# A change to a kernel

A Trainium2 kernel in raw Bass. Each change is traced through the code before it is run; then its result is given, and at the end why.

## The inputs

From the reference program:

~~~python
D_MODEL = 1024
BATCH = 1
SEQ = 128
DEPTH = 1
DEC_BATCH = 1
DEC_SEQ = 1024
PAST_LEN = 256
GRID_W = 64
D_SSM = 512
D_POOL = 256
D_CONV = 256
D_MIX = D_SSM + D_POOL + D_CONV
D_IN = D_SSM + D_POOL + 2 * D_CONV
SSM_GROUP = 16
N_SSM_GROUPS = D_SSM // SSM_GROUP
SSM_STATE = 64
POOL_WINDOWS = (2, 4, 8, 16)
N_POOL_GROUPS = len(POOL_WINDOWS)
POOL_GROUP = D_POOL // N_POOL_GROUPS
CONV_WIDTH = 31
D_FF = int(math.ceil(8 * D_MODEL / 3 / 256)) * 256
EPS = 1e-6
F32 = jnp.float32
kernel_name = 'hybrid_s5_pool_conformer_diffusion_step'
~~~

The reference program's inputs, by name, type and shape:

~~~text
x_prompt: float32 [1, 128, 1024]
x_sample: float32 [1, 1024, 1024]
state_ssm_re: float32 [1, 1, 2, 32, 64]
state_ssm_im: float32 [1, 1, 2, 32, 64]
c: float32 [1, 1024]
c_ctx: float32 [1024]
ada_w: float32 [1, 1024, 6144]
ada_b: float32 [1, 6144]
norm1_g: float32 [1, 1024]
w_in: float32 [1, 1024, 1280]
ssm_lam_re: float32 [1, 2, 32, 64]
ssm_lam_im: float32 [1, 2, 32, 64]
ssm_log_dt: float32 [1, 2, 32]
ssm_b_re: float32 [1, 2, 32, 64, 16]
ssm_b_im: float32 [1, 2, 32, 64, 16]
ssm_c_re: float32 [1, 2, 32, 16, 64]
ssm_c_im: float32 [1, 2, 32, 16, 64]
ssm_d: float32 [1, 512]
ssm_w_glu: float32 [1, 512, 512]
ssm_b_glu: float32 [1, 512]
pool_w: float32 [1, 4, 64, 64]
pool_scale: float32 [1, 256]
conv_dw_w: float32 [1, 31, 256]
conv_dw_b: float32 [1, 256]
conv_ln_g: float32 [1, 256]
conv_ln_b: float32 [1, 256]
w_out: float32 [1, 1024, 1024]
norm2_g: float32 [1, 1024]
ffn_w1: float32 [1, 1024, 2816]
ffn_w3: float32 [1, 1024, 2816]
ffn_w2: float32 [1, 2816, 1024]
final_g: float32 [1024]
~~~

## The kernel

This version passes the check below. Parts that the changes do not touch are left out, as marked.

~~~python
from contextlib import ExitStack
import numpy as np
import concourse.bass as bass
from concourse import mybir
F32 = mybir.dt.float32
F32R = mybir.dt.float32r
ACT = mybir.ActivationFunctionType
ALU = mybir.AluOpType
P = 128
D = 1024
KT = D // P
LAT, CTX = 1024, 128
T = LAT + CTX
NB, BW = 3, 384
NT = T // P
# ... lines 16 to 18 left out
EPS = 1e-6
CH = 8
G, NS, HD = 32, 64, 16
Q = G
NPAIR = G // 2
LC, CC = LAT // CH, CTX // CH
UC = LC + 1 + CC
# ... lines 26 to 31 stand in the diff
TP1 = 6.28125
TP2 = float(np.float32(TWO_PI - TP1))
TP3 = float(TWO_PI - TP1 - np.float32(TWO_PI - TP1))
ROUND = 12582912.0
V_N1, V_N2, V_GB, V_PS, V_CB, V_LG, V_LB, V_CX, V_CC = 0, 8, 16, 20, 22, 24, 26, 28, 36
# ... lines 37 to 40 left out
VO = LAT + PAD + CTX
VCTX = LAT + PAD
PZ = 8
PL = PZ + LAT + PZ + CTX + PZ
def view(t, off, dims, p0=0, n=P):
    full = t[:]
    ps = full.ap[0][0]
    return bass.AP(tensor=full.tensor, offset=full.offset + p0 * ps + off, ap=[[ps, n]] + [list(d) for d in dims])
def dview(ap, off, dims):
    return bass.AP(tensor=ap.tensor, offset=ap.offset + off, ap=[list(d) for d in dims])
def build(nc, A, O):
    ctx = ExitStack()
    def at(name, shape, off, dt=F32):
        n = int(np.prod(shape[1:])) * 4
        assert off % 32 == 0 and off + n <= LIMIT, (name, off + n)
        return nc.alloc_sbuf_tensor_at(name, shape, dt, offset=off)
    LIMIT = 229368
    O_NT = 16512
    O_WB = O_NT + 2 * KT * T * 4
    O_UZ = O_WB + 2 * Q * P * 4
    O_ST = O_UZ + 18560
    O_WS = O_ST + 2 * Q * SLOTS * 4
    O_BC = O_WS + 24576
# ... lines 64 to 70 left out
    ident = const("ident", [P, P])
# ... lines 72 to 74 left out
    NPV = VR + 2 * TAPS + 5 * Q
    pv = const("pv", [P, NPV])
    dcol = const("dcol", [32, NPAIR])
    condT = const("condT", [P, KT, 32])
    modc = const("modc", [P, 48, 2])
    gsc = const("gsc", [P, 2, KT, 2])
    O_POW = cur[0]
    powr = const("powr", [P, NPOW, Q])
    powi = const("powi", [P, NPOW, Q])
    a8i = const("a8i", [P, 2, Q])
    ss = const("ss", [P, 2 * NT])
    rstd = const("rstd", [P, NT])
    ss2 = const("ss2", [P, 2 * NT])
    rstd2 = const("rstd2", [P, NT])
    var = const("var", [P, NT])
    var2 = const("var2", [P, NT])
    edge = const("edge", [P, 34])
    scT = const("scT", [P, 3, 2, Q])
    dsel = const("dsel", [32, NPAIR, HD])
# ... lines 94 to 103 stand in the diff
    wbt = [[at(f"wbt{s}{r}", [P, 4, P], o + 2048 * (2 * s + r)) for r in range(2)] for s in range(2)]
    o += 8192
    NC = NPOW * HD
# ... lines 107 to 129 left out
    wst = [at(f"wst{i}", [P, KT, P], O_WS + 4096 * i) for i in range(2)]
    w_hi = [at(f"w_hi{i}", [P, KT, P], O_WS + 8192 + 8192 * i, F32R) for i in range(2)]
    w_lo = [at(f"w_lo{i}", [P, KT, P], O_WS + 12288 + 8192 * i, F32R) for i in range(2)]
    ad0 = [at(f"ad0{i}", [P, 2048], O_WS + 8192 + 8192 * i) for i in range(2)]
    bb = at("bb", [P, 2, Q, HD], O_BC)
    cc = at("cc", [P, 2, Q, HD], O_BC + 4096)
    bblk = at("bblk", [P, 2, Q, 32], O_BC + 8192)
# ... lines 137 to 141 left out
    wpool = at("wpool", [P, 2, P], O_WB + 28416)
# ... lines 143 to 198 left out
    def sem(name):
        if name not in sems:
            sems[name] = nc.alloc_semaphore(name)
        return sems[name]
# ... lines 203 to 205 left out
    XG = [range(0, 4), range(4, 8), range(8, 9)]
    def x_tile(i):
        return dview(A["x_sample"], i * P * D, [[D, P], [1, D]]) if i < 8 else dview(A["x_prompt"], 0, [[D, P], [1, D]])
# ... lines 209 to 214 stand in the diff
        c2 = c - 6 if c >= 6 else c
# ... lines 216 to 220 left out
    def y_out(sp, i):
        sp.wait_ge(sem("y_made"), i + 1)
        dst = dview(O[1], i * P * D, [[D, P], [1, D]]) if i < 8 else dview(O[0], 0, [[D, P], [1, D]])
        sp.dma_start(dst, xe[i % 3][:, :]).then_inc(sem(f"tile_out{i % 3}"), 16)
# ... lines 225 to 235 stand in the diff
                             dview(A["ada_b"], a * 2048 + q * 512, [[0, 32], [1, 512]])).then_inc(sem(f"ada_bias{a}_in"), 16)
        def ada_in(slots, n):
            a, k = n // KT, n % KT
            sp.dma_start(slots[k % 2][:, :],
# ... lines 240 to 245 stand in the diff
            sp.dma_start(rows[r0:r0 + n, :], dview(A[name], 0, [[P, n], [1, P]])).then_inc(sem("vectors_in"), 16)
        sp.dma_start(rtap[:, :], dview(A["conv_dw_w"], 0, [[P, 2 * TAPS], [1, P]])).then_inc(sem("vectors_in"), 16)
        for i, name in enumerate(("ssm_lam_re", "ssm_lam_im", "state_ssm_re", "state_ssm_im")):
# ... lines 249 to 260 stand in the diff
            else:
# ... lines 262 to 281 stand in the diff
                sp.wait_ge(sem("zero_column"), 2)
# ... lines 283 to 286 left out
                    sp.wait_ge(sem("v_done"), 8 * (i - 1))
# ... lines 288 to 294 stand in the diff
        sp.wait_ge(sem("z_done"), 30)
# ... lines 296 to 298 left out
        for a in (1, 2):
# ... lines 300 to 302 left out
            for n in range(KT * a, KT * a + KT):
                if n >= KT + 2:
                    sp.wait_ge(sem("ada_tile"), n - 1)
# ... lines 306 to 310 left out
        for s in range(CH):
            for par in range(2):
                sp.dma_start(view(toep, par * P, [[2 * P, NPAIR], [1, P]], 16 * s, 16),
                             dview(kb_dram, par * 16 * RK + (CH - 1 - s) * HD, [[RK, 16], [15 * HD, NPAIR], [1, P]])).then_inc(sem("toep_in"), 16)
        sp.dma_start(wo[0][:, :, :], dview(A["w_out"], 0, [[D, P], [P * D, 4], [1, D]])).then_inc(sem("wo0_in"), 16)
# ... lines 316 to 336 left out
        sp.dma_start(wglu[:, :, :], dview(A["ssm_w_glu"], 0, [[512, P], [P * 512, 4], [1, 512]])).then_inc(sem("wglu_in"), 16)
        sp.dma_start(wo[1][:, :, :], dview(A["w_out"], 512 * D, [[D, P], [P * D, 4], [1, D]])).then_inc(sem("wo1_in"), 16)
        sp.wait_ge(sem("conv_out"), 4)
        sp.dma_start(posc2[:, :], pos_cols2).then_inc(sem("posc2_in"), 16)
        def x2_out(i):
            sp.wait_ge(sem("x2_made"), 2 * (i + 1))
            sp.dma_start(dview(x2_dram, i * P * D, [[D, P], [1, D]]), xr[i % 3][:, :]).then_inc(sem(f"tile_out{i % 3}"), 16)
        for i in range(NT):
            if i >= 3:
                sp.wait_ge(sem(f"tile_out{i % 3}"), 16 * (i // 3))
                sp.wait_ge(sem("x2_normed"), i - 2)
# ... lines 348 to 359 stand in the diff
                sp.wait_ge(sem("piece_lo"), n - 2)
            dst = fst[c % 3][:, :]
            if w == "ffn_w2":
                src = A[w][0][bass.ds(tile * P, P), :]
            else:
                src = A[w][0].rearrange("(k p) n -> p k n", p=P)[:, :, bass.ds(tile * P, P)]
                dst = dst.rearrange("p (k n) -> p k n", n=P)
            sp.dma_start(dst, src).then_inc(sem(f"piece{c % 3}_in"), 16)
        def pieces_in(it, dynamic, last):
            n0 = 4 + 6 * it
# ... lines 370 to 383 left out
        sp.dma_start(fgb[:, :], dview(A["final_g"], 0, [[0, P], [1, D]])).then_inc(sem("final_g_in"), 16)
        for i in range(NT):
# ... lines 386 to 389 left out
            sp.dma_start(xe[i % 3][:, :], dview(x2_dram, i * P * D, [[D, P], [1, D]])).then_inc(sem(f"xr{i % 3}_in"), 16)
# ... lines 391 to 398 left out
    def _(pool):
        nc.gpsimd.memset(ident[:, :], 0.0).then_inc(sem("ident0"), 1)
        nc.gpsimd.memset(onesm[:, :], 1.0 / 256).then_inc(sem("ones"), 1)
        pool.wait_ge(sem("ident0"), 1)
        nc.gpsimd.affine_select(out=ident[:, :], in_=ident[:, :], compare_op=ALU.not_equal, fill=1.0,
                                base=0, pattern=[[-1, P]], channel_multiplier=1).then_inc(sem("ident"), 1)
# ... lines 405 to 416 stand in the diff
            step, base = (Q, 0) if d == 0 else (-Q, CH * Q)
            lr = view(powr, base + q0, [[1, 4], [step, NPOW], [0, HD]])
            li = view(powi, base + q0, [[1, 4], [step, NPOW], [0, HD]])
            cr = view(cc, q0 * HD, [[HD, 4], [0, NPOW], [1, HD]])
            ci = view(cc, (Q + q0) * HD, [[HD, 4], [0, NPOW], [1, HD]])
            def v3(t):
                return view(t, 0, [[NC, 4], [HD, NPOW], [1, HD]])
            if n >= 2:
                pool.wait_ge(sem(f"wc_out{n % 2}"), 32 * (n // 2))
            if n >= 1:
                pool.wait_ge(sem("wc_made"), 2 * n)
            nc.gpsimd.tensor_tensor(v3(slot[0]), lr, cr, ALU.mult).then_inc(sem("wc_terms"), 1)
            nc.gpsimd.tensor_tensor(v3(tmp[0]), li, ci, ALU.mult).then_inc(sem("wc_terms"), 1)
            nc.gpsimd.tensor_tensor(v3(slot[1]), lr, ci, ALU.mult).then_inc(sem("wc_terms"), 1)
            nc.gpsimd.tensor_tensor(v3(tmp[1]), li, cr, ALU.mult).then_inc(sem("wc_terms"), 1)
            pool.wait_ge(sem("wc_terms"), 4 * n + 2)
            nc.gpsimd.tensor_tensor(slot[0][:, :, :], slot[0][:, :, :], tmp[0][:, :, :], ALU.add).then_inc(sem("wc_made"), 1)
            pool.wait_ge(sem("wc_terms"), 4 * n + 4)
            nc.gpsimd.tensor_tensor(slot[1][:, :, :], slot[1][:, :, :], tmp[1][:, :, :], ALU.subtract).then_inc(sem("wc_made"), 1)
            pool.wait_ge(sem("wc_made"), 2 * n + 2)
# ... lines 437 to 475 stand in the diff
            ins.then_inc(sem("pool_step"), 1)
            pool.wait_ge(sem("pool_step"), n_pool[0])
        for j in range(2):
            pool.wait_ge(sem("z_evac"), NB * (5 + j))
            W0, W1 = (lambda a, b, p0=0, n=P: psum_w[p0:p0 + n, 0, a:b]), (lambda a, b, p0=0, n=P: psum_w[p0:p0 + n, 1, a:b])
            pstep(nc.gpsimd.tensor_tensor(W0(1, PL), pu[:, j, 0:PL - 1], pu[:, j, 1:PL], ALU.add))
# ... lines 482 to 487 left out
            for h, W in ((0, W0), (1, W1)):
                p0 = 64 * h
# ... lines 490 to 496 left out
            pool.sem_inc(sem("pooled"), 1)
        for j in range(2):
            pool.wait_ge(sem("z_evac"), NB * (9 + j))
            for a0, b0, n in ((PAD, 0, LAT), (PAD + LAT + PAD, LAT, CTX)):
                nc.gpsimd.tensor_tensor(vp[:, j, a0:a0 + n], vp[:, j, a0:a0 + n], sig[:, j, b0:b0 + n], ALU.mult).then_inc(sem("gated"), 1)
# ... lines 502 to 512 stand in the diff
            nc.gpsimd.tensor_tensor(lo, src, hi.bitcast(F32), ALU.subtract).then_inc(sem("piece_lo"), 1)
        def f_low(it, f):
            for n in range(NB):
                b = NB * f + n
                pool.wait_ge(sem("f_hi"), 2 * NB * it + b + 1)
                nc.gpsimd.tensor_tensor(f_lo[:, f, n * BW:(n + 1) * BW], fv[b % 2][:, :],
                                        f_hi[:, f, n * BW:(n + 1) * BW].bitcast(F32), ALU.subtract).then_inc(sem("f_lo"), 1)
        def lows(it, last):
            n0 = 4 + 6 * it
# ... lines 522 to 539 left out
    B = PS
# ... lines 541 to 545 left out
    def _(pe):
        mm, tr = nc.tensor.matmul, nc.tensor.transpose
        pe.wait_ge(sem("ident"), 1)
        pe.wait_ge(sem("vectors_in"), 240)
        pe.wait_ge(sem("dt_rows"), 1)
        tr(B[6][:, 0:VR], rows[:, :], ident[0:VR, 0:VR])
        tr(B[6][:, X_TAP:X_TAP + 2 * TAPS], rtap[:, :], ident[0:2 * TAPS, 0:2 * TAPS])
# ... lines 553 to 564 stand in the diff
                pe.wait_ge(sem(f"ada{k % 2}_in"), 16 * (n // 2 + 1))
# ... lines 566 to 584 stand in the diff
                if k == 0:
                    pe.wait_ge(sem("x_normed"), grp[-1] + 1)
# ... lines 587 to 603 stand in the diff
                    last = three(B[ZB[b]][:, 0:BW], w_hi[i % 2][:, k, :], w_lo[i % 2][:, k, :],
                                 nt_hi[:, k, b * BW:(b + 1) * BW], nt_lo[:, k, b * BW:(b + 1) * BW], k == 0, k == KT - 1)
                last.then_inc(sem("z_done"), 1)
# ... lines 607 to 615 left out
        def state_inputs(j):
            pe.wait_ge(sem(f"u{j}_in"), 128)
# ... lines 618 to 642 left out
        pe.wait_ge(sem("mod_evac"), 2)
        ada(2, ad1, B[0], B[1])
        pe.wait_ge(sem("bblk"), 2)
# ... lines 646 to 666 left out
        pe.wait_ge(sem("mod_evac"), 3)
# ... lines 668 to 687 left out
        for c in range(8):
# ... lines 689 to 693 left out
            for i in range(2):
                gp = 2 * c + i
                for par in range(2):
                    out = B[(2, 4)[c % 2] + par][:, UC * i:UC * i + UC]
                    p0 = 64 * par
# ... lines 699 to 719 left out
        for src, ready, done in ((cacc, "conv_made", "mean_done"), (lnw, "dev_squared", "var_done")):
# ... lines 721 to 748 left out
        for i in range(NT):
            for h in range(2):
                c = 2 * i + h
                if c >= 4:
                    pe.wait_ge(sem("x2_made"), c - 3)
                for k in range(KT):
                    src = yms if k < 4 else ymp
# ... lines 756 to 798 left out
        pe.wait_ge(sem("f_made"), 2 * NB * NFB)
        gate_rows(2, 2, B[0:4], "g2_rows")
    @block.scalar
    def _(act):
        A_ = nc.scalar.activation
        act.wait_ge(sem("pv_evac"), 2)
        for who, v in enumerate((V_CX, V_CC)):
            A_(condT[:, :, 16 * who:16 * who + 16], view(pv, v, [[1, KT], [0, 16]]), ACT.Silu).then_inc(sem("cond"), 1)
        A_(prm[:, 0, :], pv[:, X_DT:X_DT + Q], ACT.Exp).then_inc(sem("dt"), 1)
        act.wait_ge(sem("lam_dt"), 2)
        A_(prm[:, 3, :], prm[:, 1, :], ACT.Exp).then_inc(sem("polar"), 1)
# ... lines 810 to 849 stand in the diff
                    act.wait_ge(sem("h_split"), n - 1)
                w = P * len(grp)
                who = 0 if g == 2 else 1
# ... lines 853 to 865 stand in the diff
                act.wait_ge(sem("z_done"), NB * i + b + 1)
# ... lines 867 to 881 left out
        def wb_out(j):
            for d in range(2):
                for r in range(2):
                    c = 4 * j + 2 * d + r
                    if c == 0:
                        act.wait_ge(sem("raws_turned"), 4)
                    act.wait_ge(sem("wb_turned"), c + 1)
                    q0 = NPAIR * d + 4 * j
                    A_(wb[:, r, q0:q0 + 4, :], B[c % 2][:, :].rearrange("p (q n) -> p q n", n=P), ACT.Copy).then_inc(sem("wb_evac"), 1)
        def v_out(j):
            for d in range(2):
                for pp in range(4):
# ... lines 894 to 896 left out
                    if c == 0:
# ... lines 898 to 905 stand in the diff
                v_out(3)
                act.wait_ge(sem("gaps"), 12)
# ... lines 908 to 912 left out
                v_out(1)
# ... lines 914 to 920 stand in the diff
            act.wait_ge(sem("kb_done"), c + 1)
            bank = B[(7, 2)[c % 2]]
            n, o = (P, 7 * HD) if c < 4 else (7 * HD, 0)
            A_(view(kb, 4 * (c % 4) * 15 * HD + o, [[15 * HD, 4], [1, n]], 0, 32), view(bank, 0, [[P, 4], [1, n]], 0, 32), ACT.Copy).then_inc(sem("kb_evac"), 1)
        for j in range(2):
            for b in range(NB):
                n = NB * j + b
                act.wait_ge(sem("pool_done"), n + 1)
                A_(ymp[:, j, b * BW:(b + 1) * BW], B[n % 2][:, 0:BW], ACT.Copy, scale=pv[:, V_PS + j:V_PS + j + 1]).then_inc(sem("pool_evac"), 1)
        act.wait_ge(sem("fin_turned"), 1)
        for r in range(2):
            A_(fin[:, r, :], B[6][0:Q, P * r:P * r + P], ACT.Copy).then_inc(sem("fin_evac"), 1)
        for c in range(8):
# ... lines 934 to 937 left out
            for par in range(2):
                A_(view(yb[j % 2], (4 * (c % 2) + par) * UC, [[2 * UC, 2], [1, UC]]),
                   view(B[(2, 4)[c % 2] + par], 0, [[UC, 2], [1, UC]]), ACT.Gelu_apprx_tanh).then_inc(sem("y_evac"), 1)
        for m in range(4):
            for b, (c0, n) in enumerate(GB):
                act.wait_ge(sem("glu_done"), NB * m + b + 1)
# ... lines 944 to 963 left out
        for i in range(NT):
# ... lines 965 to 967 left out
            act.wait_ge(sem("x2_made"), 2 * i + 2)
            for h in range(2):
                A_(xn2[:, 512 * h:512 * h + 512], xr[i % 3][:, 512 * h:512 * h + 512], ACT.Square, accum_out=ss2[:, 2 * i + h:2 * i + h + 1]).then_inc(sem("squares"), 1)
            act.wait_ge(sem("inverse_ms"), 3 + i + 1)
            A_(rstd2[:, i:i + 1], var2[:, i:i + 1], ACT.Sqrt).then_inc(sem("rstd"), 1)
            act.wait_ge(sem("rstd"), 3 + i + 1)
# ... lines 974 to 977 left out
            for k in range(KT):
                last = A_(h2f[:, k, :], B[(2 * i + k // 4) % 4][:, P * (k % 4):P * (k % 4) + P], ACT.Identity,
                          scale=gsc[:, 1, k, who:who + 1], bias=modc[:, 24 + k, who:who + 1])
            last.then_inc(sem("h2_evac"), 1)
        def piece_hi(n, c, after=None):
# ... lines 983 to 986 left out
            hi, _, src = piece(c)
# ... lines 988 to 1000 left out
        def iteration(it, first, last):
            n0 = 4 + 6 * it
# ... lines 1003 to 1022 left out
                A_(te[i % 2][:, 512 * h:512 * h + 512], xe[i % 3][:, 512 * h:512 * h + 512], ACT.Square, accum_out=ss[:, 2 * i + h:2 * i + h + 1]).then_inc(sem("squares"), 1)
            act.wait_ge(sem("inverse_ms"), 3 + NT + i + 1)
            A_(rstd[:, i:i + 1], var[:, i:i + 1], ACT.Sqrt).then_inc(sem("rstd"), 1)
            act.wait_ge(sem("rstd"), 3 + NT + i + 1)
            A_(xe[i % 3][:, :], xe[i % 3][:, :], ACT.Copy, scale=rstd[:, i:i + 1]).then_inc(sem("end_normed"), 1)
    @block.vector
    def _(dve):
        TT, TS, STT = nc.vector.tensor_tensor, nc.vector.tensor_scalar, nc.vector.scalar_tensor_tensor
        steps = [0]
        def step(ins):
            steps[0] += 1
            ins.then_inc(sem("dve_step"), 1)
            dve.wait_ge(sem("dve_step"), steps[0])
        dve.wait_ge(sem("log_dt_in"), 16)
        nc.vector.tensor_copy(view(rlam, 4 * P, [[NS, 2], [1, NS]], 0, Q), view(ldt, 0, [[1, 2], [0, NS]], 0, Q)).then_inc(sem("dt_rows"), 1)
        dve.wait_ge(sem("params_turned"), 1)
        nc.vector.tensor_copy(pv[:, :], B[6][:, 0:NPV]).then_inc(sem("pv_evac"), 1)
# ... lines 1040 to 1047 left out
        for a, b, turn in ((4, 5, 0.0), (6, 7, 0.25)):
            step(TS(p_(a), p_(2), 1.0 / TWO_PI, turn, ALU.mult, ALU.add))
            step(TS(p_(a), p_(a), ROUND, None, ALU.add))
            step(TS(p_(a), p_(a), ROUND, None, ALU.subtract))
            step(STT(p_(b), p_(a), -TP1, p_(2), ALU.mult, ALU.add))
            step(STT(p_(b), p_(a), -TP2, p_(b), ALU.mult, ALU.add))
            step(STT(p_(b), p_(a), -TP3, p_(b), ALU.mult, ALU.add))
# ... lines 1055 to 1062 stand in the diff
        step(TT(p_(10), lre, lre, ALU.mult))
        step(TT(p_(11), lim, lim, ALU.mult))
        step(TT(p_(10), p_(10), p_(11), ALU.add))
        step(nc.vector.reciprocal(p_(10), p_(10)))
        step(TS(p_(11), powr[:, 1, :], -1.0, None, ALU.add))
# ... lines 1068 to 1075 left out
        for lo, n in ((1, 1), (2, 2), (4, 4)):
# ... lines 1077 to 1079 left out
            dr, di = powr[:, lo + 1:lo + 1 + n, :], powi[:, lo + 1:lo + 1 + n, :]
            step(TT(t0, br, sr, ALU.mult))
            step(TT(t1, bi, si, ALU.mult))
            step(TT(dr, t0, t1, ALU.subtract))
# ... lines 1084 to 1091 stand in the diff
        bout = lambda r: view(bb, r * Q * HD, [[1, HD], [HD, Q]])
        tv = [view(wbt_tmp[i], 0, [[1, HD], [HD, Q]]) for i in range(2)]
# ... lines 1094 to 1097 left out
        TT(bout(0), bout(0), tv[0], ALU.subtract).then_inc(sem("bb_made"), 1)
        TT(bout(1), bout(1), tv[1], ALU.add).then_inc(sem("bb_made"), 1)
        dve.wait_ge(sem("ident"), 1)
# ... lines 1101 to 1118 stand in the diff
                dve.wait_ge(sem("h_evac"), n + 1)
                hi, lo = nt_hi[:, k, c0:c0 + w], nt_lo[:, k, c0:c0 + w]
                nc.vector.tensor_copy(hi, hf[n % 2][:, 0:w]).then_inc(sem("h_hi"), 1)
# ... lines 1122 to 1130 stand in the diff
            step_, base = (-Q, (CH - 1) * Q) if d == 0 else (Q, 0)
            lr = view(powr, base + q0, [[1, 4], [step_, CH], [0, HD]])
            li = view(powi, base + q0, [[1, 4], [step_, CH], [0, HD]])
            br = view(bb, q0 * HD, [[HD, 4], [0, CH], [1, HD]])
            bi = view(bb, (Q + q0) * HD, [[HD, 4], [0, CH], [1, HD]])
# ... lines 1136 to 1146 left out
            TT(v3(tmp[1]), li, br, ALU.mult).then_inc(sem("wbt_terms"), 1)
            dve.wait_ge(sem("wbt_terms"), 4 * n + 2)
# ... lines 1149 to 1156 stand in the diff
            w_low(j + 2)
        dve.wait_ge(sem("wbt_made"), 16)
        nc.vector.tensor_copy(a8r[:, :], powr[:, CH, :]).then_inc(sem("a8_copied"), 1)
# ... lines 1160 to 1168 stand in the diff
            nc.vector.tensor_copy(view(st, (r * Q + NPAIR) * SLOTS + BSH, [[SLOTS, NPAIR]]), pv[:, x + NPAIR:x + Q]).then_inc(sem("h0"), 1)
            nc.vector.memset(view(st, (r * Q + NPAIR) * SLOTS, [[SLOTS, NPAIR]]), 0.0).then_inc(sem("h0"), 1)
# ... lines 1171 to 1173 left out
        count = [0]
# ... lines 1175 to 1180 left out
        def scan_step(chains):
# ... lines 1182 to 1184 left out
            for name, t, base, dstep, k in chains:
                dve.wait_ge(sem(name), 4 * k + 1)
                TT(tt(t, 2), tt(t, 0), state(base, dstep, k + 1), ALU.add).then_inc(sem(name), 1)
            for name, t, base, dstep, k in chains:
                dve.wait_ge(sem(name), 4 * k + 3)
                TT(state(base, dstep, k + 1), tt(t, 2), tt(t, 1), ALU.add).then_inc(sem(name), 1)
# ... lines 1191 to 1198 left out
        dve.wait_ge(sem("mod_evac"), 3)
        STT(gsc[:, 1, :, :], modc[:, 32:40, :], 1.0, view(pv, V_N2, [[1, KT], [0, 2]]), ALU.add, ALU.mult).then_inc(sem("gsc2"), 1)
        dve.wait_ge(sem("gated"), 4)
        for tap in range(TAPS):
            for j in range(2):
                w = pv[:, X_TAP + 2 * tap + j:X_TAP + 2 * tap + j + 1]
                src = vp[:, j, tap:tap + VO]
# ... lines 1206 to 1216 left out
        for b in range(NB):
            dve.wait_ge(sem("mean_done"), b + 1)
            dve.wait_ge(sem("conv_made"), 2)
            for j in range(2):
                TT(cacc[:, j, 389 * b:389 * b + 389], cacc[:, j, 389 * b:389 * b + 389], B[1 + b][:, 0:389], ALU.subtract).then_inc(sem("deviation"), 1)
        for b in range(NB):
            dve.wait_ge(sem("var_done"), b + 1)
            step(TS(view(sig, 389 * b, [[1, 389]]), B[1 + b][:, 0:389], EPS, None, ALU.add))
            nc.vector.reciprocal(view(sig, 389 * b, [[1, 389]]), view(sig, 389 * b, [[1, 389]])).then_inc(sem("inverse_var"), 1)
# ... lines 1226 to 1231 left out
        def h2_split(i):
# ... lines 1233 to 1236 left out
            TT(lo, h2f[:, :, :], hi.bitcast(F32), ALU.subtract).then_inc(sem("h2_split"), 1)
# ... lines 1238 to 1244 stand in the diff
                c = 2 * i + h
                dve.wait_ge(sem("o_done"), c + 1)
                if c >= 1:
                    dve.wait_ge(sem("x2_made"), c)
                step(TT(tg[:, :], B[4 + c % 4][:, :], g1b[:, who, 512 * h:512 * h + 512], ALU.mult))
                TT(xr[i % 3][:, 512 * h:512 * h + 512], xr[i % 3][:, 512 * h:512 * h + 512], tg[:, :], ALU.add).then_inc(sem("x2_made"), 1)
            dve.wait_ge(sem("x2_made"), 2 * i + 2)
            inverse_ms(ss2, var2, i, i + 1, "inverse_ms", "squares", 2 * NT + 2 * i + 2)
# ... lines 1253 to 1259 stand in the diff
                    b = NB * f + n
                    g = 2 * NB * it + b
# ... lines 1262 to 1266 left out
        def gather(it, first):
            if not first:
                dve.wait_ge(sem("acc_done"), 2 * NT * it)
            for c in range(2 * NT):
# ... lines 1271 to 1274 left out
                else:
                    TT(a, a, B[4 + c % 4][:, :], ALU.add).then_inc(sem("acc_done"), 1)
# ... lines 1277 to 1289 left out
                dve.wait_ge(sem("squares"), 4 * NT + 2 * (i - 1))
# ... lines 1291 to 1299 left out
def shape_constants():
# ... lines 1301 to 1306 left out
    for g, w in enumerate((2, 4, 8, 16)):
        p0, j = 64 * (g % 2), g // 2
# ... lines 1309 to 1325 left out
~~~

## The check

Each version is built for the chip and then run in the instruction-level simulator with its race detector on. The run must end, and the outputs must be finite and agree with the reference within bounds. A version can fail by a data race, a semaphore race, a deadlock, NaN or inf, wrong values, a read of memory that it has not written, or a refusal by the build. The simulator fills memory that was never written with NaN and refuses most reads of bytes that still belong to an earlier tile.

## Change 1, to the kernel above

~~~diff
--- before.py
+++ after.py
@@ -26,6 +26,7 @@
 SLOTS = UC + 1
 BSH = CC + 1
 NPOW = CH + 1
+POOL_LOW = 6
 FB = 2
 NFB = DFF // P // FB
 TWO_PI = 6.283185307179586
@@ -94,10 +95,10 @@
     a8r = const("a8r", [P, Q])
     nt_hi = at("nt_hi", [P, KT, T], O_NT, F32R)
     nt_lo = at("nt_lo", [P, KT, T], O_NT + KT * T * 4, F32R)
-    raw = [at(f"raw{i}", [32, 2 * HD * NS], O_WB + i * 8192) for i in range(4)]
-    xt = [at(f"xt{i}", [P, D], O_UZ + i * 4096) for i in range(4)]
+    raw = [at(f"raw{i}", [32, 2 * HD * NS], O_NT + 40960 + i * 8192) for i in range(4)]
+    xt = [at(f"xt{i}", [P, D], (O_UZ if i < 4 else O_WB - 16384) + i * 4096) for i in range(NT)]
     posc = at("posc", [P, 512], O_UZ + 16384)
-    posr = [at(f"posr{i}", [P, 512], O_BC + 8192 + i * 2048) for i in range(2)]
+    posr = [at(f"posr{i}", [P, 512], (O_WB + 20480 if i < 6 else O_BC + 8192 - 12288) + i * 2048) for i in range(8)]
     o = O_ST
     wbt_tmp = [at(f"wbt_tmp{i}", [P, 4, P], o + 2048 * i) for i in range(2)]
     o += 4096
@@ -209,6 +210,8 @@
     def pos_tile(i):
         return dview(A["pos_rows"], 2 * i * 512, [[512, 2], [0, GRID_W], [1, 512]])
     pos_cols2 = dview(A["pos_cols"], 0, [[0, 2], [512, GRID_W], [1, 512]])
+    def low_ready(i):
+        return (sem("w_in_lo"), i + 1) if i < POOL_LOW else (sem("w_in_lo_pool"), i + 1 - POOL_LOW)
     def piece_count(n, c):
         return 16 * (c // 3 + 1) + (n - c) // 6 * 32 if isinstance(n, int) else (n - c) * 16 // 3 + 16 * (c // 3 + 1)
     def piece(c):
@@ -225,11 +228,9 @@
     @block.sync
     def _(sp):
         def x_in(i):
-            sp.dma_start(xt[i % 4][:, :], x_tile(i)).then_inc(sem(f"x{i % 4}_in"), 16)
+            sp.dma_start(xt[i][:, :], x_tile(i)).then_inc(sem(f"x{i}_in"), 16)
             if i < 8:
-                if i >= 2:
-                    sp.wait_ge(sem("pos_added"), i - 1)
-                sp.dma_start(posr[i % 2][:, :], pos_tile(i)).then_inc(sem(f"posr{i % 2}_in"), 16)
+                sp.dma_start(posr[i][:, :], pos_tile(i)).then_inc(sem(f"x{i}_in"), 16)
         def ada_bias(a):
             for q in range(4):
                 sp.dma_start(abias[a][32 * q:32 * q + 32, :],
@@ -240,6 +241,8 @@
                          dview(A["ada_w"], k * P * 6 * D + a * 2048, [[6 * D, P], [1, 2048]])).then_inc(sem(f"ada{k % 2}_in"), 16)
         def w_in_load(i):
             sp.dma_start(wst[i % 2][:, :, :], dview(A["w_in"], i * P, [[D_IN, P], [P * D_IN, KT], [1, P]])).then_inc(sem(f"w_in{i % 2}_in"), 16)
+        ada_in(ad0, 0)
+        ada_in(ad0, 1)
         for name, r0, n in (("norm1_g", V_N1, 8), ("norm2_g", V_N2, 8), ("ssm_b_glu", V_GB, 4), ("pool_scale", V_PS, 2),
                             ("conv_dw_b", V_CB, 2), ("conv_ln_g", V_LG, 2), ("conv_ln_b", V_LB, 2),
                             ("c_ctx", V_CX, 8), ("c", V_CC, 8)):
@@ -249,12 +252,9 @@
             sp.dma_start(rlam[:, i, :], dview(A[name], 0, [[P, Q], [1, P]])).then_inc(sem("vectors_in"), 16)
         sp.dma_start(dn[:, :], dview(A["ssm_d"], 0, [[32, NPAIR], [1, 32]])).then_inc(sem("vectors_in"), 16)
         sp.dma_start(ldt[:, :], dview(A["ssm_log_dt"], 0, [[2, Q], [1, 2]])).then_inc(sem("log_dt_in"), 16)
-        ada_in(ad0, 0)
-        ada_in(ad0, 1)
         sp.dma_start(posc[:, :], pos_cols2).then_inc(sem("posc_in"), 16)
-        ada_bias(0)
-        for i in range(2):
-            x_in(i)
+        x_in(0)
+        x_in(1)
         for i, name in enumerate(("ssm_b_re", "ssm_b_im", "ssm_c_re", "ssm_c_im")):
             if i < 2:
                 sp.dma_start(raw[i][:, :], dview(A[name], 0, [[2048, Q], [1, 2048]])).then_inc(sem("raws_in"), 16)
@@ -262,20 +262,18 @@
                 for par in range(2):
                     sp.dma_start(view(raw[i], par * NS, [[P, HD], [1, NS]], 0, Q),
                                  dview(A[name], par * HD * NS, [[2048, Q], [NS, HD], [1, NS]])).then_inc(sem("raws_in"), 16)
-        x_in(2)
-        x_in(3)
-        sp.dma_start(edge[:, :], A["pool_edges"]).then_inc(sem("edges_in"), 16)
         for n in range(2, KT):
             sp.wait_ge(sem("ada_tile"), n - 1)
             ada_in(ad0, n)
+            x_in(n)
+        x_in(8)
+        ada_bias(0)
         w_in_load(0)
         w_in_load(1)
-        for i in range(4, NT):
-            sp.wait_ge(sem("xT_bank"), 8 * (i // 4))
-            x_in(i)
+        sp.dma_start(edge[:, :], A["pool_edges"]).then_inc(sem("edges_in"), 16)
         for i in range(10):
             if i + 2 < 10:
-                sp.wait_ge(sem("w_in_lo"), i + 1)
+                sp.wait_ge(*low_ready(i))
                 w_in_load(i + 2)
             if i < 4:
                 sp.wait_ge(sem("z_evac"), NB * (i + 1))
@@ -288,7 +286,7 @@
                 for s in range(CH):
                     sp.dma_start(u8[i % 2][16 * s:16 * s + 16, :, :],
                                  dview(z_dram, i * P * CH * UC + s * UC, [[CH * UC, 16], [16 * CH * UC, 8], [1, UC]])).then_inc(sem(f"u{i}_in"), 16)
-        sp.wait_ge(sem("wpool_zero"), 1)
+        sp.wait_ge(sem("gaps"), 13)
         for g in range(4):
             h = 64 * (g % 2)
             sp.dma_start(wpool[h:h + 64, g // 2, h:h + 64], dview(A["pool_w"], g * 4096, [[64, 64], [1, 64]])).then_inc(sem("wpool_in"), 16)
@@ -348,12 +346,12 @@
             sp.dma_start(xr[i % 3][:, :], x_tile(i)).then_inc(sem(f"xr{i % 3}_in"), 16)
             if i < 8:
                 if i >= 2:
-                    sp.wait_ge(sem("pos_added"), 8 + i - 1)
+                    sp.wait_ge(sem("pos_half"), 2 * (8 + i - 1))
                 sp.dma_start(posr2[i % 2][:, :], pos_tile(i)).then_inc(sem(f"posr{i % 2}_in"), 16)
             if i >= 1:
                 x2_out(i - 1)
         x2_out(NT - 1)
-        sp.wait_ge(sem("g1_used"), 2 * NT)
+        sp.wait_ge(sem("x2_made"), 2 * NT)
         sp.wait_ge(sem("h2_split"), NT)
         def piece_in(n, c, w, tile, dynamic):
             if dynamic or n >= 3:
@@ -405,12 +403,9 @@
         def pos_add(i):
             if i == 0:
                 pool.wait_ge(sem("posc_in"), 16)
-            pool.wait_ge(sem(f"x{i % 4}_in"), 16 * (i // 4 + 1))
-            pool.wait_ge(sem(f"posr{i % 2}_in"), 16 * (i // 2 + 1))
-            nc.gpsimd.tensor_tensor(xt[i % 4][:, 0:512], xt[i % 4][:, 0:512], posr[i % 2][:, :], ALU.add).then_inc(sem("pos_half"), 1)
-            nc.gpsimd.tensor_tensor(xt[i % 4][:, 512:1024], xt[i % 4][:, 512:1024], posc[:, :], ALU.add).then_inc(sem("pos_half"), 1)
-            pool.wait_ge(sem("pos_half"), 2 * (i + 1))
-            pool.sem_inc(sem("pos_added"), 1)
+            pool.wait_ge(sem(f"x{i}_in"), 32)
+            nc.gpsimd.tensor_tensor(xt[i][:, 0:512], xt[i][:, 0:512], posr[i][:, :], ALU.add).then_inc(sem("pos_half"), 1)
+            nc.gpsimd.tensor_tensor(xt[i][:, 512:1024], xt[i][:, 512:1024], posc[:, :], ALU.add).then_inc(sem("pos_half"), 1)
         def wc_piece(n):
             d, q0 = n // 4, 4 * n
             slot, tmp = wct[n % 2], wct_tmp
@@ -437,39 +432,36 @@
             for r in range(2):
                 pool.dma_start(dview(wc_dram, (r * Q + q0) * NC, [[2 * Q * NC, P], [1, 4 * NC]]),
                                view(slot[r], 0, [[1, 4 * NC]])).then_inc(sem(f"wc_out{n % 2}"), 16)
-        for i in range(4):
+        for i in range(8):
             pos_add(i)
         pool.wait_ge(sem("powers"), 1)
         pool.wait_ge(sem("cc_evac"), 2)
-        for n in range(3):
-            wc_piece(n)
-        for i in range(4, 8):
-            pos_add(i)
-            if i % 2:
-                wc_piece(3 + i // 2 - 2)
-        for n in range(5, 8):
-            wc_piece(n)
+        wc_piece(0)
         pool.wait_ge(sem("xT_bank"), 24)
         for s in range(2):
             nc.gpsimd.memset(zp[s][:, :, LC:LC + 1], 0.0).then_inc(sem("zero_column"), 1)
-        for r in range(1):
-            nc.gpsimd.memset(bblk[:, :, :, :], 0.0).then_inc(sem("bblk0"), 1)
-        pool.wait_ge(sem("bblk0"), 1)
-        for par in range(2):
-            p0 = 64 * par
-            nc.gpsimd.tensor_copy(view(bblk, 16 * par, [[32, 2 * Q], [1, HD]], p0, 64),
-                                  view(bb, 0, [[HD, 2 * Q], [1, HD]], p0, 64)).then_inc(sem("bblk"), 1)
-        pool.wait_ge(sem("bblk"), 2)
+        for n in range(1, 8):
+            wc_piece(n)
         pool.wait_ge(sem("v_done"), 32)
         for j in range(2):
             for o0 in (0, PZ + LAT, PL - PZ):
                 nc.gpsimd.memset(pu[:, j, o0:o0 + PZ], 0.0).then_inc(sem("gaps"), 1)
             for o0 in (0, PAD + LAT, VL - PAD):
                 nc.gpsimd.memset(vp[:, j, o0:o0 + PAD], 0.0).then_inc(sem("gaps"), 1)
-        nc.gpsimd.memset(wpool[:, :, :], 0.0).then_inc(sem("wpool_zero"), 1)
+        nc.gpsimd.memset(wpool[:, :, :], 0.0).then_inc(sem("gaps"), 1)
+        for i in range(POOL_LOW, 10):
+            if i == POOL_LOW + 1:
+                nc.gpsimd.memset(bblk[:, :, :, :], 0.0).then_inc(sem("bblk0"), 1)
+            pool.wait_ge(sem("w_in_hi"), i + 1)
+            nc.gpsimd.tensor_tensor(w_lo[i % 2][:, :, :], wst[i % 2][:, :, :], w_hi[i % 2][:, :, :].bitcast(F32), ALU.subtract).then_inc(low_ready(i)[0], 1)
+        pool.wait_ge(sem("bblk0"), 1)
+        for par in range(2):
+            p0 = 64 * par
+            nc.gpsimd.tensor_copy(view(bblk, 16 * par, [[32, 2 * Q], [1, HD]], p0, 64),
+                                  view(bb, 0, [[HD, 2 * Q], [1, HD]], p0, 64)).then_inc(sem("bblk"), 1)
         pool.wait_ge(sem("edges_in"), 16)
         pool.wait_ge(sem("gaps"), 12)
-        steps = 0
+        pool.wait_ge(sem("bblk"), 2)
         n_pool = [0]
         def pstep(ins):
             n_pool[0] += 1
@@ -502,11 +494,9 @@
         pool.wait_ge(sem("posc2_in"), 16)
         for i in range(8):
             pool.wait_ge(sem(f"xr{i % 3}_in"), 16 * (i // 3 + 1))
-            pool.wait_ge(sem(f"posr{i % 2}_in"), 64 + 16 * (i // 2 + 1))
+            pool.wait_ge(sem(f"posr{i % 2}_in"), 16 * (i // 2 + 1))
             nc.gpsimd.tensor_tensor(xr[i % 3][:, 0:512], xr[i % 3][:, 0:512], posr2[i % 2][:, :], ALU.add).then_inc(sem("pos_half"), 1)
             nc.gpsimd.tensor_tensor(xr[i % 3][:, 512:1024], xr[i % 3][:, 512:1024], posc2[:, :], ALU.add).then_inc(sem("pos_half"), 1)
-            pool.wait_ge(sem("pos_half"), 16 + 2 * (i + 1))
-            pool.sem_inc(sem("pos_added"), 1)
         def piece_lo(n, c):
             pool.wait_ge(sem("piece_hi"), n + 1)
             hi, lo, src = piece(c)
@@ -553,12 +543,13 @@
         for i in range(5):
             tr(B[6][:, X_LRE + Q * i:X_LRE + Q * (i + 1)], rlam[:, i, :], ident[0:Q, 0:Q])
         tr(B[7][0:32, 0:NPAIR], dn[:, :], ident[0:NPAIR, 0:NPAIR]).then_inc(sem("params_turned"), 1)
-        pe.wait_ge(sem("raws_in"), 96)
-        for i in range(4):
-            for h in range(HD):
-                src = view(raw[i], h, [[HD, P]], 0, Q) if i < 2 else view(raw[i], h * P, [[1, P]], 0, Q)
-                last = tr(B[i][:, h * Q:(h + 1) * Q], src, ident[0:Q, 0:Q])
-            last.then_inc(sem("raws_turned"), 1)
+        def raws_turn():
+            pe.wait_ge(sem("raws_in"), 96)
+            for i in range(4):
+                for h in range(HD):
+                    src = view(raw[i], h, [[HD, P]], 0, Q) if i < 2 else view(raw[i], h * P, [[1, P]], 0, Q)
+                    last = tr(B[i][:, h * Q:(h + 1) * Q], src, ident[0:Q, 0:Q])
+                last.then_inc(sem("raws_turned"), 1)
         def ada(a, slots, bank, tbank):
             for k in range(KT):
                 n = KT * a + k
@@ -566,19 +557,21 @@
                 for q in range(4):
                     last = mm(bank[32 * q:32 * q + 32, :], condT[:, k, :], slots[k % 2][:, 512 * q:512 * q + 512], start=(k == 0), stop=False)
                 last.then_inc(sem("ada_tile"), 1)
-            pe.wait_ge(sem(f"ada_bias{a}_in"), 64 if a == 0 else 64)
+                if n == 3:
+                    raws_turn()
+            pe.wait_ge(sem(f"ada_bias{a}_in"), 64)
             for q in range(4):
                 last = mm(bank[32 * q:32 * q + 32, :], ident[32 * q:32 * q + 32, 32 * q:32 * q + 32], abias[a][32 * q:32 * q + 32, :], start=False, stop=True)
             last.then_inc(sem("ada_bank"), 1)
+            if a == 0:
+                x_turns(0, 4)
             pe.wait_ge(sem("ada_row"), a + 1)
             for b in range(4):
                 last = tr(tbank[:, P * b:P * b + P], arow[a][:, P * b:P * b + P], ident[:, :])
             last.then_inc(sem("mod_turned"), 1)
-        pe.wait_ge(sem("cond"), 2)
-        ada(0, ad0, B[4], B[5])
-        n = 0
-        for grp in XG:
-            for k in range(KT):
+        def x_turns(n0, n1):
+            for n in range(n0, n1):
+                grp, k = XG[n // KT], n % KT
                 if n == 0:
                     pe.wait_ge(sem("bb_made"), 2)
                     pe.wait_ge(sem("cc_evac"), 2)
@@ -587,17 +580,21 @@
                 if n >= 4:
                     pe.wait_ge(sem("h_evac"), n - 3)
                 for t, i in enumerate(grp):
-                    last = tr(B[n % 4][:, P * t:P * t + P], xt[i % 4][:, P * k:P * k + P], ident[:, :])
+                    last = tr(B[n % 4][:, P * t:P * t + P], xt[i][:, P * k:P * k + P], ident[:, :])
                 last.then_inc(sem("xT_bank"), 1)
-                n += 1
+        pe.wait_ge(sem("cond"), 2)
+        ada(0, ad0, B[4], B[5])
+        x_turns(4, 2 * KT)
         def z_tile(i):
-            pe.wait_ge(sem("w_in_lo"), i + 1)
+            pe.wait_ge(*low_ready(i))
             for b in range(NB):
                 n = NB * i + b
                 if n < 3:
                     pe.wait_ge(sem("mod_evac"), 1)
                     pe.wait_ge(sem("squares"), 2 * NT)
-                    pe.wait_ge(sem("h_split"), 24)
+                    pe.wait_ge(sem("h_split"), KT * (n + 1))
+                    if n == 1:
+                        x_turns(2 * KT, 3 * KT)
                 else:
                     pe.wait_ge(sem("z_evac"), n - 2)
                 for k in range(KT):
@@ -810,40 +807,48 @@
         act.wait_ge(sem("angles"), 2)
         A_(prm[:, 8, :], prm[:, 5, :], ACT.Sin).then_inc(sem("polar"), 1)
         A_(prm[:, 9, :], prm[:, 7, :], ACT.Sin).then_inc(sem("polar"), 1)
-        act.wait_ge(sem("raws_turned"), 3)
-        A_(view(cc, 0, [[1, HD], [HD, Q]]), B[2][:, :], ACT.Copy).then_inc(sem("cc_evac"), 1)
-        act.wait_ge(sem("raws_turned"), 4)
-        A_(view(cc, Q * HD, [[1, HD], [HD, Q]]), B[3][:, :], ACT.Copy, scale=-1.0).then_inc(sem("cc_evac"), 1)
         def mod_out(a, bank, tbank):
             act.wait_ge(sem("ada_bank"), a + 1)
             A_(arow[a][:, :], bank[:, :], ACT.Copy).then_inc(sem("ada_row"), 1)
             act.wait_ge(sem("mod_turned"), a + 1)
             A_(view(modc, 32 * a, [[2, 4], [8, 4], [1, 2]]), view(tbank, 0, [[P, 4], [32, 4], [16, 2]]), ACT.Copy).then_inc(sem("mod_evac"), 1)
         nsq = 0
-        n = 0
         for g, grp in enumerate(XG):
-            if g == 1:
-                act.wait_ge(sem("xT_bank"), 8)
             for i in grp:
                 if i < 8:
-                    act.wait_ge(sem("pos_added"), i + 1)
+                    act.wait_ge(sem("pos_half"), 2 * (i + 1))
                 else:
-                    act.wait_ge(sem("x0_in"), 48)
+                    act.wait_ge(sem("x8_in"), 16)
                 for h in range(2):
                     if nsq >= 2:
                         act.wait_ge(sem("squares"), nsq - 1)
-                    A_(B[6 + h][:, :], xt[i % 4][:, 512 * h:512 * h + 512], ACT.Square, accum_out=ss[:, 2 * i + h:2 * i + h + 1]).then_inc(sem("squares"), 1)
+                    A_(B[6 + h][:, :], xt[i][:, 512 * h:512 * h + 512], ACT.Square, accum_out=ss[:, 2 * i + h:2 * i + h + 1]).then_inc(sem("squares"), 1)
                     nsq += 1
             i0, i1 = grp[0], grp[-1] + 1
             act.wait_ge(sem("inverse_ms"), g + 1)
             A_(rstd[:, i0:i1], var[:, i0:i1], ACT.Sqrt).then_inc(sem("rstd"), 1)
             act.wait_ge(sem("rstd"), g + 1)
             for i in grp:
-                A_(xt[i % 4][:, :], xt[i % 4][:, :], ACT.Copy, scale=rstd[:, i:i + 1]).then_inc(sem("x_normed"), 1)
+                A_(xt[i][:, :], xt[i][:, :], ACT.Copy, scale=rstd[:, i:i + 1]).then_inc(sem("x_normed"), 1)
             if g == 0:
-                mod_out(0, B[4], B[5])
-                act.wait_ge(sem("gsc1"), 1)
-                act.wait_ge(sem("mod_evac"), 1)
+                act.wait_ge(sem("raws_turned"), 3)
+                A_(view(cc, 0, [[1, HD], [HD, Q]]), B[2][:, :], ACT.Copy).then_inc(sem("cc_evac"), 1)
+                act.wait_ge(sem("raws_turned"), 4)
+                A_(view(cc, Q * HD, [[1, HD], [HD, Q]]), B[3][:, :], ACT.Copy, scale=-1.0).then_inc(sem("cc_evac"), 1)
+        mod_out(0, B[4], B[5])
+        act.wait_ge(sem("gsc1"), 1)
+        act.wait_ge(sem("mod_evac"), 1)
+        def w_high(i):
+            act.wait_ge(sem(f"w_in{i % 2}_in"), 16 * (i // 2 + 1))
+            if i < 2:
+                act.wait_ge(sem("ada_tile"), 8)
+            else:
+                act.wait_ge(sem("z_done"), NB * (i - 1))
+            nc.scalar.copy(w_hi[i % 2][:, :, :], wst[i % 2][:, :, :]).then_inc(sem("w_in_hi"), 1)
+        n = 0
+        for g, grp in enumerate(XG):
+            if g >= 1:
+                w_high(g - 1)
             for k in range(KT):
                 act.wait_ge(sem("xT_bank"), n + 1)
                 if n >= 2:
@@ -853,13 +858,6 @@
                 A_(hf[n % 2][:, 0:w], B[n % 4][:, 0:w], ACT.Identity, scale=gsc[:, 0, k, who:who + 1],
                    bias=modc[:, k, who:who + 1]).then_inc(sem("h_evac"), 1)
                 n += 1
-        def w_high(i):
-            act.wait_ge(sem(f"w_in{i % 2}_in"), 16 * (i // 2 + 1))
-            if i < 2:
-                act.wait_ge(sem("ada_tile"), 8)
-            else:
-                act.wait_ge(sem("z_done"), NB * (i - 1))
-            nc.scalar.copy(w_hi[i % 2][:, :, :], wst[i % 2][:, :, :]).then_inc(sem("w_in_hi"), 1)
         def z_out(i):
             for b in range(NB):
                 src = B[ZB[b]]
@@ -898,8 +896,6 @@
                         for s in range(2):
                             act.wait_ge(sem(f"wc_out{s}"), 128)
                     A_(view(st, q * SLOTS + 1, [[Q * SLOTS, 2], [1, UC]]), view(B[VB[c % 3]], 0, [[UC, 2], [1, UC]]), ACT.Copy).then_inc(sem("v_evac"), 1)
-        w_high(0)
-        w_high(1)
         for i in range(10):
             if i == 4:
                 v_out(2)
@@ -914,7 +910,7 @@
             if i + 2 < 10:
                 w_high(i + 2)
         mod_out(1, B[0], B[1])
-        act.wait_ge(sem("a8_made"), 2)
+        act.wait_ge(sem("a8_copied"), 3)
         act.wait_ge(sem("wc_made"), 16)
         mod_out(2, B[0], B[1])
         for c in range(8):
@@ -1055,8 +1051,8 @@
             if turn:
                 step(TS(p_(b), p_(b), TWO_PI / 4, None, ALU.add))
             TS(p_(b), p_(b), 3.1415925, -3.1415925, ALU.min, ALU.max).then_inc(sem("angles"), 1)
-        nc.vector.memset(powr[:, 0, :], 1.0).then_inc(sem("unit"), 1)
-        nc.vector.memset(powi[:, 0, :], 0.0).then_inc(sem("unit"), 1)
+        step(nc.vector.memset(powr[:, 0, :], 1.0))
+        step(nc.vector.memset(powi[:, 0, :], 0.0))
         dve.wait_ge(sem("polar"), 3)
         TT(powr[:, 1, :], p_(3), p_(9), ALU.mult)
         step(TT(powi[:, 1, :], p_(3), p_(8), ALU.mult))
@@ -1084,8 +1080,14 @@
             step(TT(t0, br, si, ALU.mult))
             step(TT(t1, bi, sr, ALU.mult))
             step(TT(di, t0, t1, ALU.add))
-        dve.wait_ge(sem("unit"), 2)
         dve.sem_inc(sem("powers"), 1)
+        def inverse_ms(s, v, i0, i1, name, ready, count):
+            dve.wait_ge(sem(ready), count)
+            n = i1 - i0
+            step(TT(v[:, i0:i1], view(s, 2 * i0, [[2, n]]), view(s, 2 * i0 + 1, [[2, n]]), ALU.add))
+            step(TS(v[:, i0:i1], v[:, i0:i1], 1.0 / D, EPS, ALU.mult, ALU.add))
+            nc.vector.reciprocal(v[:, i0:i1], v[:, i0:i1]).then_inc(sem(name), 1)
+        inverse_ms(ss, var, XG[0][0], XG[0][-1] + 1, "inverse_ms", "squares", 2 * (XG[0][-1] + 1))
         dve.wait_ge(sem("raws_turned"), 2)
         qre, qim = view(prm, 12 * Q, [[0, HD], [1, Q]]), view(prm, 13 * Q, [[0, HD], [1, Q]])
         bank = lambda b: B[b][:, :].rearrange("p (h q) -> p h q", q=Q)
@@ -1101,18 +1103,18 @@
         step(TT(dsel[:, 0, :], ident[0:32, 0:16], ident[0:32, 16:32], ALU.add))
         step(nc.vector.tensor_copy(view(dsel, HD, [[HD, NPAIR - 1], [1, HD]], 0, 32), view(dsel, 0, [[0, NPAIR - 1], [1, HD]], 0, 32)))
         TT(dsel[:, :, :], dsel[:, :, :], view(dcol, 0, [[1, NPAIR], [0, HD]], 0, 32), ALU.mult).then_inc(sem("dsel"), 1)
-        def inverse_ms(s, v, i0, i1, name, ready, count):
-            dve.wait_ge(sem(ready), count)
-            n = i1 - i0
-            step(TT(v[:, i0:i1], view(s, 2 * i0, [[2, n]]), view(s, 2 * i0 + 1, [[2, n]]), ALU.add))
-            step(TS(v[:, i0:i1], v[:, i0:i1], 1.0 / D, EPS, ALU.mult, ALU.add))
-            nc.vector.reciprocal(v[:, i0:i1], v[:, i0:i1]).then_inc(sem(name), 1)
+        def w_low(i):
+            dve.wait_ge(sem("w_in_hi"), i + 1)
+            TT(w_lo[i % 2][:, :, :], wst[i % 2][:, :, :], w_hi[i % 2][:, :, :].bitcast(F32), ALU.subtract).then_inc(low_ready(i)[0], 1)
+        for g in (1, 2):
+            inverse_ms(ss, var, XG[g][0], XG[g][-1] + 1, "inverse_ms", "squares", 2 * (XG[g][-1] + 1))
+        dve.wait_ge(sem("mod_evac"), 1)
+        STT(gsc[:, 0, :, :], modc[:, 8:16, :], 1.0, view(pv, V_N1, [[1, KT], [0, 2]]), ALU.add, ALU.mult).then_inc(sem("gsc1"), 1)
+        dve.wait_ge(sem("raws_turned"), 4)
         n = 0
         for g, grp in enumerate(XG):
-            inverse_ms(ss, var, grp[0], grp[-1] + 1, "inverse_ms", "squares", 2 * (grp[-1] + 1))
-            if g == 0:
-                dve.wait_ge(sem("mod_evac"), 1)
-                STT(gsc[:, 0, :, :], modc[:, 8:16, :], 1.0, view(pv, V_N1, [[1, KT], [0, 2]]), ALU.add, ALU.mult).then_inc(sem("gsc1"), 1)
+            if g >= 1:
+                w_low(g - 1)
             for k in range(KT):
                 w = P * len(grp)
                 c0 = P * grp[0]
@@ -1122,9 +1124,6 @@
                 dve.wait_ge(sem("h_hi"), n + 1)
                 TT(lo, hf[n % 2][:, 0:w], hi.bitcast(F32), ALU.subtract).then_inc(sem("h_split"), 1)
                 n += 1
-        def w_low(i):
-            dve.wait_ge(sem("w_in_hi"), i + 1)
-            TT(w_lo[i % 2][:, :, :], wst[i % 2][:, :, :], w_hi[i % 2][:, :, :].bitcast(F32), ALU.subtract).then_inc(sem("w_in_lo"), 1)
         def wbt_piece(j, d):
             n = 2 * j + d
             q0 = NPAIR * d + 4 * j
@@ -1149,8 +1148,6 @@
             TT(out[0][:, :, :], out[0][:, :, :], tmp[0][:, :, :], ALU.subtract).then_inc(sem("wbt_made"), 1)
             dve.wait_ge(sem("wbt_terms"), 4 * n + 4)
             TT(out[1][:, :, :], out[1][:, :, :], tmp[1][:, :, :], ALU.add).then_inc(sem("wbt_made"), 1)
-        w_low(0)
-        w_low(1)
         for j in range(4):
             wbt_piece(j, 0)
             wbt_piece(j, 1)
@@ -1160,9 +1157,6 @@
         TS(a8i[:, 0, :], powi[:, CH, :], -1.0, None, ALU.mult).then_inc(sem("a8_copied"), 1)
         nc.vector.tensor_copy(a8i[:, 1, :], powi[:, CH, :]).then_inc(sem("a8_copied"), 1)
         dve.wait_ge(sem("a8_copied"), 3)
-        dve.sem_inc(sem("a8_made"), 2)
-        for i in range(6, 10):
-            w_low(i)
         dve.wait_ge(sem("v_evac"), 32)
         for r, x in enumerate((X_HRE, X_HIM)):
             nc.vector.tensor_copy(view(st, r * Q * SLOTS, [[SLOTS, NPAIR]]), pv[:, x:x + NPAIR]).then_inc(sem("h0"), 1)
@@ -1238,7 +1232,7 @@
         for i in range(NT):
             who = 0 if i == 8 else 1
             if i < 8:
-                dve.wait_ge(sem("pos_added"), 8 + i + 1)
+                dve.wait_ge(sem("pos_half"), 2 * (8 + i + 1))
             else:
                 dve.wait_ge(sem("xr2_in"), 48)
             for h in range(2):
@@ -1253,7 +1247,6 @@
             if i >= 1:
                 h2_split(i - 1)
         h2_split(NT - 1)
-        dve.sem_inc(sem("g1_used"), 2 * NT)
         def hidden(it, first):
             for f in range(FB):
                 for n in range(NB):
~~~

### Trace

1. Hunks in order.
- `POOL_LOW = 6`.
- `raw` moves to `O_NT + 40960`; `xt` becomes nine tiles; `posr` eight tiles.
- `low_ready(i)`: `w_in_lo` for i<6, `w_in_lo_pool` after.
- `x_in`: semaphore `x{i}_in` per tile, shared by x and posr; no `pos_added` wait.
- SP: `ada_in` first, all `x_in` early, `ada_bias(0)` and `edge` later; `gaps` 13; `pos_half`; `x2_made` replaces `g1_used`.
- POOL: eight `pos_add`, `wc_piece(0)`, `xT_bank` 24, pieces 1-7; low parts 6-9; `bblk` memset moved; `posr` counts lose 64.
- PE: `raws_turn` after ada tile 3; `x_turns` split 0-4, 4-16, 16-24; `h_split` waits 8, 16, 24.
- ACT: all three groups normed first; `cc` copies after group 0; `mod_out(0)` after; `w_high(0,1)` inside the h loop; `a8_copied`.
- DVE: `unit` replaced by `step`; `inverse_ms` hoisted; `raws_turned` 4; `w_low(0,1)` inside the split loop; `w_low(6..9)` removed.

2. Addresses. KT·T·4 = 36864, so `nt_hi` is O_NT+0..36864 and `nt_lo` runs to 73728. `raw` is 40960..73728, inside `nt_lo`, partitions 0-31. The WB region is 2·32·128·4 = 32768 bytes. `xt[4..8]` sit at O_WB+0..20480; `posr[0..5]` at O_WB+20480..32768, ending at O_UZ. `posr[6]` is O_BC−4096+12288 = O_BC+8192 and `posr[7]` is O_BC+10240, both inside `bblk`. The new tiles do not overlap one another.

3. Is `raw` still read when `nt_lo` is written? DVE has `dve.wait_ge(sem("raws_turned"), 4)` before the split loop. The fourth increment sits on the last transpose, and the Trainium skill, PSUM page, states that matmuls complete in program order. Closed.

4. Counts. `x{i}_in` gets two DMAs and POOL waits 32, the full count; `x8_in` gets one, ACT waits 16. `pos_half` reaches 16 after eight tiles. In the second phase DVE waits 2(8+i+1): 18 for i=0, 32 for i=7. SP at i=2 waits 18, the reader of `posr2[0]`. `posr{0,1}_in` now starts at zero there, so 16(i//2+1) fits. `gaps` has 12 memsets plus `wpool`, 13. `w_in_lo` reaches 6 on DVE (0, 1, then `w_low(j + 2)` for j=0..3); `w_in_lo_pool` reaches 4. SP at i=7 waits pool 2; PE at i=9 waits pool 4. All agree.

5. Is there a cycle at start-up? SP: `ada_in(n)` needs `ada_tile` n−1; raws are issued before that loop. PE: tiles 0-3, `raws_turn`, tiles 4-7, bias, `ada_bank`, then `x_turns(0, 4)` needs `bb_made` 2, `cc_evac` 2, `x_normed` 4. ACT group 0 needs `pos_half` 8, which needs `x_in(3)` (after `ada_tile` 2), and `inverse_ms` 1, which DVE gives after `powers` on `squares` 8. `cc_evac` follows `raws_turned` 4; `bb_made` follows `raws_turned` 2. ACT groups 1 and 2 need x8 (after `ada_tile` 6) and DVE `inverse_ms` 2, 3, which come after `bb_made`. `mod_out(0)` gives `ada_row`, PE gives `mod_turned`, then `mod_evac`, `gsc1`. No cycle.

6. Is there a cycle in the h loop? PE n=4..15 waits `h_evac` n−3. ACT n=0..7, `w_high(0)` (needs `w_in0_in`, `ada_tile` 8), n=8..15, `w_high(1)`, then `xT_bank` 17. PE `z_tile(0)` waits `w_in_lo` 1, given after DVE n=7. Block 0 waits `h_split` 8; block 1 waits 16, then `x_turns(16, 24)`; block 2 waits 24. ACT n=16 waits `h_split` 15, met. DVE `w_low(1)` needs `w_in_hi` 2, given before ACT n=16. The chain runs.

7. Do z blocks read finished columns? BW=384. Block 0 reads 0..383 (group 0 covers 0..511, `h_split` 8); block 1 reads 384..767 (16); block 2 reads 768..1151 (24). Covered. Block 0 now writes `B[ZB[0]]` while ACT reads `B[n % 4]`; the `ZB` line is left out. The printed waits `mod_evac` 1 and `squares` 18 guard banks 4-7, which the turns do not touch.

8. PSUM at `raws_turn`: it writes B0-B3 between ada matmuls into B4; the zero region is one bank, so the B4 group keeps its bits. `x_turns` overwrites B0-B3 after `bb_made` and `cc_evac`. `w_hi[0]` aliases `ad0[0]` and waits `ada_tile` 8; `w_lo[0]` follows `w_in_hi`. Closed.

9. POOL chain. `wc_piece(1..7)` wait for `xT_bank` 24, given inside `z_tile(0)`. `v_done` 32 is a PE count; ACT's `v_out` waits `wc_out` 128 at c==0, which POOL reaches without `v_done`. POOL's low part 6 needs `w_in_hi` 7, from `w_high(6)` at ACT i=4, after `v_out(2)`, which needs PE's state inputs. The placement of `state_inputs` among the z tiles is left out. ACT calls `v_out(3)` and waits `gaps` 12 inside its loop, and `gaps` already followed `v_done` 32; SP waits `v_done` 8(i−1) only for i<4. The gap memsets place `v_done` 32 before the pool outputs, so before z tile 6 is needed. POOL's later `z_evac` waits come after part 9, which needs `z_done` 24, which needs only part 7. No cycle in the printed lines.

10. WB region reuse. `wb_out` on ACT follows the h loop, whose last trip waits `xT_bank` 24, the last read of `xt[8]`. `posr[0..5]` reads end by `pos_half` 16, which ACT waited. `wpool` at O_WB+28416 overlaps `posr[3..5]`; its memset follows `xT_bank` 24, which follows `x_normed` 8 and so `pos_half` 16. The same chain orders the `bblk` memset after the `posr[6..7]` reads. `zp` memsets keep their `xT_bank` 24 wait.

11. POOL low parts. `w_lo[i % 2]` was last read by z tile i−2; `w_high(i)` waits `z_done` NB(i−1), and POOL waits `w_in_hi` i+1. `wst` reload waits `low_ready(i)`. Operands are SBUF, and the float32r output form matches `piece_lo`: the output is rounded by a compute engine, with no PSUM operand. The `bblk` copies read `bb` after `cc_evac`, `xT_bank` 24 and thus `bb_made`; `bblk0` orders them after the memset; PE waits `bblk` 2.

12. Removed relays. `step` orders both `powr`/`powi` memsets before `powers`. `a8_copied` 3 is the count DVE waited before `a8_made`. `g1_used` followed `h2_split(NT-1)`; SP now waits `x2_made` 18, which follows every `g1b` read through `step`, and `h2_split` 9. ACT's dropped `xT_bank` 8 wait guarded slot reuse that no longer exists. `abias[0]` is loaded later, and PE waits 64.

13. Weighing. No count disagrees and no printed cycle closes. The riskiest new access is DVE writing `nt_lo` over `raw`, closed by `dve.wait_ge(sem("raws_turned"), 4)`; next is the `bblk` memset over `posr[6..7]`, closed through `xT_bank` 24. Remaining risk lies in unprinted aliases and the PE order. The version is expected to pass.

Verdict before the run: it passes the check (chance of passing: 69 in 100).

### Result

The version failed with a data race.

~~~text
RaceCondition: Serialization hazard (Pool instruction with Q7 core 4 reading SBUF partitions 64-79 then Pool instruction with Q7 core 0 reading SBUF partitions 64-79): the earlier instruction is Pool instruction #108 and engine Pool is only synchronized with Pool instructions through #106 when the current instruction issues; two Q7 cores both reading, or both writing, the same 16 SBUF partitions at the same time can corrupt data and hang the Pool engine (seen on trn2 hardware). Make the Pool engine wait for the earlier instruction's completion before it issues the current one.
Earlier instruction:
I-821 :  PL TensorTensor wait:S[w_in_hi]>=10 out=[dt.float32r@w_lo1_129_set:[[1024, 128], [1, 1024]]] in=[dt.float32@wst1_125_set:[[1024, 128], [1, 1024]], dt.float32@w_hi1_127_set:[[1024, 128], [1, 1024]]] op=AluOpType.subtract  update:S[w_in_lo_pool]++1
Current instruction:
I-824 :  PL TensorCopy out=[dt.float32@bblk_134_set+131088:[[2048, 64], [32, 64], [1, 16]]] in=[dt.float32@bb_132_set+65536:[[1024, 64], [1, 1024]]]  update:S[bblk]++1
~~~

## Trying a fix

The message names two Pool instructions. I-821, #108, is the low part of i = 9: it waits `w_in_hi` 10 and spans 128 partitions, so core 4 reads 64-79. I-824 is the `par = 1` copy of `bb`, which starts at partition 64, so core 0 reads 64-79. Between them the only wait is `pool.wait_ge(sem("bblk0"), 1)`, which covers the memset before low part 7. The wait for `w_in_hi` 10 adds low part 7, through `z_done` 24, but neither part 8 nor part 9. Change 1 set this off by placing the Pool low-part loop directly before the copies. A repair can wait for part 9's completion: `w_in_lo_pool` 4, all four parts. The other printed half-partition Pool work starts behind `bblk` 2 and runs in `pstep`, which waits each time.

~~~diff
--- before.py
+++ after.py
@@ -456,4 +456,5 @@
             nc.gpsimd.tensor_tensor(w_lo[i % 2][:, :, :], wst[i % 2][:, :, :], w_hi[i % 2][:, :, :].bitcast(F32), ALU.subtract).then_inc(low_ready(i)[0], 1)
         pool.wait_ge(sem("bblk0"), 1)
+        pool.wait_ge(*low_ready(9))
         for par in range(2):
             p0 = 64 * par
~~~

`low_ready(9)` gives `w_in_lo_pool` and count 4, reached only when low parts 6 to 9 have all completed, so both `bblk` copies issue after #108. No later increment of that semaphore exists, and its four producers stand earlier in Pool's own stream, so the wait closes no cycle. The copies touch different partitions and need no wait between them. The remaining risk is a second fault in later, unprinted aliases or in the relays that the change removed. Chance of passing: 82 in 100.

The patched version passed the check.

The run confirms that waiting for `w_in_lo_pool` 4 removes the hazard; the patched version was not run on a chip. The patch cures the fault and gives up overlap between the last two subtractions and the copies. It also holds the `par = 0` copy, which starts at partition 0 and needed no wait. That the other half-partition Pool work "runs in `pstep`" rests partly on left-out lines. The printed code shows no second place to mend.

## Why change 1 failed

The message gives the deciding rule: two Q7 cores must not both read, or both write, the same 16 partitions at the same time. I-821 and I-824 read different tensors, so the rule goes by partitions and not by tensors. The Trainium skill, GPSIMD Engine Reference, states that consecutive Pool instructions are no barrier between cores. Before the change, the memset was the last Pool instruction ahead of the copies and its wait was enough. On trn2 such an overlap has been seen to corrupt data and hang the engine; whether it occurs depends on timing.

The trace in hindsight. Step 11 went wrong: "The `bblk` copies read `bb` after `cc_evac`, `xT_bank` 24 and thus `bb_made`; `bblk0` orders them after the memset". Both orders are true, but the step checked orders only between accesses of the same bytes. It never looked at the copies' new neighbours on POOL.

The printed code shows the gap. The memset sits under `if i == POOL_LOW + 1`, so three subtractions are issued after it and `bblk0` no longer marks the latest Pool instruction. Step 9 itself found that part 9 "needs only part 7", which should have raised the question of parts 8 and 9.

Step 13 therefore ranked the wrong accesses as riskiest. The addresses of step 2 and the counts of step 4 recount correctly. Step 10 has a slip that changes nothing: `wpool` takes 2·128·4 = 1024 bytes and ends at O_WB+29440, so it overlaps `posr[3]` and `posr[4]` but not `posr[5]`, and the order argued there still holds. The trace named no fault.

To carry over. When Pool instructions are moved or added, look for two whose operands share partitions but start at different partitions, in either order, so that different Q7 cores serve the same 16 partitions. Where both read or both write there, check that the earlier one is known to be complete before the later one issues, even where the tensors differ. A kept wait may now cover an instruction that is no longer the last one issued.
